# A change to a kernel

A Trainium2 kernel in raw Bass. Each change is traced through the code before it is run; then its result is given, and at the end why.

## The inputs

From the reference program:

~~~python
D_MODEL = 1024
BATCH = 1
SEQ = 512
DEPTH = 1
CONV_CH = D_MODEL
CONV_WIDTH = 31
HEAD_DIM = 64
N_Q_HEADS = 16
N_KV_HEADS = 2
GROUP = N_Q_HEADS // N_KV_HEADS
ATTN_W = N_Q_HEADS * HEAD_DIM
KV_W = N_KV_HEADS * HEAD_DIM
WINDOW = 128
BLOCK = 128
ROPE_THETA = 10000.0
PEER_HEADS = 8
N_KEYS = 128
N_EXPERTS = N_KEYS * N_KEYS
PEER_DKEY = 256
PEER_DHALF = PEER_DKEY // 2
PEER_TOPK = 16
PEER_CHUNK = 128
IN_COLS = 2 * CONV_CH + ATTN_W + 2 * KV_W + 2 * D_MODEL
EPS = 1e-6
NEG = -1e30
PLE_DIM = 256
D_FF = 2816
GLA_HEADS = 4
GLA_DK = 128
GLA_DV = 256
GLA_LOWRANK = 16
GLA_TAU = 16.0
GLA_CHUNK = 64
DSA_HEADS = 8
DSA_LATENT = 128
IDX_HEADS = 8
IDX_DIM = 64
TOPK_MAX = 256
Q_BLOCK = 128
REL_BUCKETS = 32
REL_MAX_DIST = 128
D_IN = sum(IN_SIZES)
_drawn_inputs = setup_inputs
def setup_inputs(seed=0):
    out = dict(first_inputs(seed))
    for name, value in second_inputs(seed + 1).items():
        if name != "x":
            out[name + "_2"] = value
    return out
def setup_inputs(seed=0):
    import zlib
    import numpy as np
    out = dict(_drawn_inputs(seed))
    spreads = {}
    factors = {'norm1_g': 4.358,
     'b_in': 5.183,
     'conv_b': 5.337,
     'conv_ln_g': 4.688,
     'conv_ln_b': 8.0,
     'attn_sinks': 8.0,
     'norm2_g': 5.932,
     'gla_alpha_b_2': 4.569,
     'gla_out_norm_2': 3.973,
     'ckv_norm_2': 6.699,
     'ffn2_norm_2': 3.331,
     'ple_norm_2': 6.674}
    for name, (base, spread) in spreads.items():
        noise = np.random.default_rng([zlib.crc32(name.encode()), seed]).standard_normal(out[name].shape)
        drawn = base * np.exp(spread * noise) if base else spread * noise
        out[name] = __import__('jax').numpy.asarray(drawn.astype(out[name].dtype))
    for name, factor in factors.items():
        out[name] = (out[name] * factor).astype(out[name].dtype)
    return out
~~~

## The kernel

This version passes the check below. Parts that the changes do not touch are left out, as marked.

~~~python
from contextlib import ExitStack
import numpy as np
import concourse.bass as bass
from concourse import mybir
F32 = mybir.dt.float32
BF16 = mybir.dt.bfloat16
F32R = mybir.dt.float32r
I32 = mybir.dt.int32
U32 = mybir.dt.uint32
ALU = mybir.AluOpType
ACT = mybir.ActivationFunctionType
AX = mybir.AxisListType
P = 128
S = 512
D = 1024
KT = D // P
NB = S // P
# ... lines 18 to 24 stand in the diff
DH = 8
SEL = 128
EPS = 1e-6
# ... lines 28 to 39 stand in the diff
    ("f2_in", 44), ("f2_out", 22), ("ple_proj", 2), ("ple_gate", 8),
]
START = {}
SLOTS = 0
for _name, _k in STREAM:
    START[_name] = SLOTS
    SLOTS += _k
COLS = [
    ("norm1", 8), ("b_glu", 16), ("b_q", 8), ("b_k", 2), ("b_gates", 16), ("conv_w", 8 * TAPS),
    ("conv_b", 8), ("ln_g", 8), ("ln_b", 8), ("norm2", 8), ("final1", 8), ("ffn1_n", 8),
# ... lines 50 to 58 left out
SQ = {"ident": 0, "mean": 128, "rot": 256, "iota": 384}
MAXD = 639
class Signal:
    def __init__(self, nc, ctx, name):
        self.sem = ctx.enter_context(nc.semaphore(name))
        self.n = 0
        self.first = 1
    def by_dma(self):
        self.first = 0
        return self
    def plan(self, k):
        base = self.n
        self.n += k
        return base
    def wait(self, e, value):
        e.wait_ge(self.sem, value + self.first)
def build(nc, a, out, stop=99, start=0):
    ctx = ExitStack()
    queues = {"pe": [], "act": [], "dve": [], "pool": [], "sp": []}
    def on(engine):
        def put(f):
            queues[engine].append(f)
            return f
        return put
    def sb(c, name, shape, dt=F32):
        return c.enter_context(nc.sbuf_tensor(name, shape, dt))
    def two_names(c, plain, rounded, shape):
        with ExitStack() as first:
            one = sb(first, plain, shape)
        return one, sb(c, rounded, shape, F32R)
# ... lines 89 to 91 left out
    def sig(name):
        if name not in signals:
            signals[name] = Signal(nc, ctx, "s_" + name)
        return signals[name]
    def tile(T, t):
        if isinstance(t, int):
            return T[:, t, :]
        return T[:, bass.ds(t, 1), :].rearrange("p a s -> p (a s)")
    def col(T, c):
        return T[:, c:c + 1] if isinstance(c, int) else T[:, bass.ds(c, 1)]
    def view(ap, *dims):
        return bass.AP(tensor=ap.tensor, offset=ap.offset, ap=[ap.ap[0], *[list(d) for d in dims]])
    X = sb(ctx, "x_res", [P, KT, S])
    H, Hh = two_names(ctx, "h_norm", "h_norm_hi", [P, KT, S])
    ring = sb(ctx, "ring", [P, RING, D])
# ... lines 107 to 110 left out
    PS = ctx.enter_context(nc.psum_tensor("ps", [P, 8, 512], F32))
# ... lines 112 to 114 left out
    iota = sq[:, SQ["iota"]:SQ["iota"] + P]
# ... lines 116 to 119 left out
    arrive = [ctx.enter_context(nc.semaphore(f"s_slot{r}")) for r in range(RING)]
    slot_done = sig("slot_done")
# ... lines 122 to 125 left out
    on("act")(lambda e: e.sem_inc(evac_act.sem, 4))
    on("dve")(lambda e: e.sem_inc(evac_dve.sem, 4))
# ... lines 128 to 130 left out
    on("dve")(lambda e: e.sem_inc(glu_done.sem, 2))
    glu_done.n = 2
    slot_done.n = 0
    @on("sp")
    def _(e):
        e.dma_start(cst[:, :], a["cols"]).then_inc(s_const.sem, 16)
        e.dma_start(X[:, :, :], a["xT"].rearrange("(k p) s -> p k s", p=P)).then_inc(s_const.sem, 16)
        e.dma_start(sq[:, :], a["squares"]).then_inc(s_const.sem, 16)
        for r in range(RING):
            e.dma_start(ring[:, r, :], a["stream"][r]).then_inc(arrive[r], 16)
        with e.Fori(1, total // RING) as i:
            for r in range(RING):
                slot_done.wait(e, (i - 1) * RING + r + 1)
                e.dma_start(ring[:, r, :], a["stream"][i * RING + r]).then_inc(arrive[r], 16)
        for n in range(total // RING * RING, total):
            slot_done.wait(e, n - RING + 1)
            e.dma_start(ring[:, n % RING, :], a["stream"][n]).then_inc(arrive[n % RING], 16)
    CONST_IN = 48
    s_held = sig("held")
    def held(e):
        e.sem_inc(s_held.sem, 1)
# ... lines 152 to 158 left out
            def f(e):
                e.drain().then_inc(phase.sem, 1)
                phase.wait(e, want)
            on(name)(f)
    def use_slot(e, n0, i, per, r):
        n = n0 + r
        e.wait_ge(arrive[n % RING], i * (16 * per // RING) + 16 * (n // RING + 1))
        return ring[:, n % RING, :]
    def tiles_of(slot):
        return slot.rearrange("p (k c) -> p k c", k=KT)
    s_hi, s_lo = sig("slot_hi"), sig("slot_lo")
    class Split:
        def __init__(self, m, name, first, count, buffers=RING):
            self.parts = sb(m, name, [P, buffers, 2, D], F32R)
            self.buffers = buffers
            self.base = s_hi.plan(count) - first
            s_lo.plan(count)
        def hi(self, e, i, per, n):
            b = n % self.buffers
            e.wait_ge(arrive[n % RING], i * (16 * per // RING) + 16 * (n // RING + 1))
            slot_done.wait(e, i * per + (n - self.buffers + 1))
            e.activation(self.parts[:, b, 0, :], ring[:, n % RING, :], ACT.Copy)\
                .then_inc(s_hi.sem, 1)
        def lo(self, e, i, per, n):
            b = n % self.buffers
            s_hi.wait(e, i * per + (n + self.base + 1))
            held(e)
            e.tensor_tensor(self.parts[:, b, 1, :], ring[:, n % RING, :],
                            self.parts[:, b, 0, :].bitcast(F32), ALU.subtract).then_inc(s_lo.sem, 1)
        def use(self, e, i, per, n):
            s_lo.wait(e, i * per + (n + self.base + 1))
            return [tiles_of(self.parts[:, n % self.buffers, v, :]) for v in range(2)]
        def lows(self, first, count):
            @on("pool")
            def _(e):
                self.loop(e, self.lo, first, count)
        def loop(self, e, f, first, count):
            if count >= 8:
                with e.Fori(0, count // 4) as i:
                    for r in range(4):
                        f(e, i, 4, first + r)
                first, count = first + count // 4 * 4, count % 4
# ... lines 201 to 207 stand in the diff
        n0 = START[name]
        fbase = free.n
        others = [(s, s.n) for s in (evac_act, evac_dve, glu_done)]
        def one(e, i, r):
            w = tiles_of(use_slot(e, n0, i, 4, r))
            free.wait(e, i * 4 + (fbase + r - 3))
            for k in range(KT):
                if first_wait and isinstance(i, int) and i == 0 and r == 0:
                    first_wait[0].wait(e, first_wait[1] + k + 1)
                m = e.matmul(PS[:, banks[r], :], w[:, k, :], rhs(k), start=k == 0, stop=k == KT - 1)
            m.then_inc(slot_done.sem, 1)
        @on("pe")
        def _(e):
            for s, v in others:
                s.wait(e, v)
            for r in range(min(4, n)):
                one(e, 0, r)
            if n >= 8:
                with e.Fori(1, n // 4) as i:
                    for r in range(4):
                        one(e, i, r)
        return n0
    def evacuate(engine, name, n, op, done, before=None, banks=(0, 1, 2, 3)):
        n0 = START[name]
        done.plan(n)
        @on(engine)
        def _(e):
            if before:
                before(e)
            def one(i, r):
                slot_done.wait(e, i * 4 + (n0 + r + 1))
# ... lines 239 to 249 left out
    def rms_norm(gain, dst=H, bank=7, ready=None, split=None):
        b_sq, b_mm, b_root, b_h, b_inv = (s_sq.plan(KT), s_sqmm.plan(KT), s_root.plan(1),
# ... lines 252 to 255 left out
        def _(e):
            for k in range(KT):
# ... lines 258 to 263 left out
                e.activation(norm_sq[:, k % 2, :], X[:, k, :], ACT.Square).then_inc(s_sq.sem, 1)
            s_sqmm.wait(e, b_mm + KT)
            if b_h:
                s_h.wait(e, b_h)
            e.activation(norm_r[:, :], PS[:, bank, :], ACT.Sqrt, bias=c_("eps")).then_inc(s_root.sem, 1)
            if split:
                for k in range(KT):
                    s_np.wait(e, b_np + k + 1)
                    e.activation(Hh[:, k, :], split[1][:, k % 4, :], ACT.Copy).then_inc(s_nh.sem, 1)
        @on("pe")
        def _(e):
            for k in range(KT):
                s_sq.wait(e, b_sq + k + 1)
                e.matmul(PS[:, bank, :], mean, norm_sq[:, k % 2, :], start=k == 0,
                         stop=k == KT - 1).then_inc(s_sqmm.sem, 1)
        @on("dve")
        def _(e):
# ... lines 281 to 283 left out
            if split:
                low, t = split
                for k in range(KT + 1):
# ... lines 287 to 290 left out
                    if k:
                        s_nh.wait(e, b_nh + k)
                        e.tensor_tensor(low[:, k - 1, :], t[:, (k - 1) % 4, :],
                                        Hh[:, k - 1, :].bitcast(F32), ALU.subtract).then_inc(s_h.sem, 1)
# ... lines 295 to 299 left out
    def finish(last=None):
# ... lines 301 to 313 left out
        seeded = [x.sem for x in signals.values() if x.first]
        queues["pool"].insert(0, lambda e: [e.sem_inc(x, 1) for x in seeded + [go]])
# ... lines 316 to 325 left out
    def glu(name, pairs, tmp, act, func, value, first_wait, split=None, low=None):
        n0 = START[name]
# ... lines 328 to 336 left out
        def _(e):
            for s, v in others:
                s.wait(e, v)
            def one(e, i, r):
                for j in range(2):
# ... lines 342 to 353 left out
                    m.then_inc(slot_done.sem, 1)
# ... lines 355 to 367 left out
        def _(e):
            def one(e, i, r):
                slot_done.wait(e, i * 4 + (n0 + 2 * r + 2))
                glu_gate.wait(e, i * 2 + (b_gate + r + 1))
                value(e, i * 2 + r, PS[:, 2 * r + 1, :], tmp[:, r, :]).then_inc(glu_done.sem, 1)
            loop(e, one)
# ... lines 374 to 378 left out
    def mixer1():
# ... lines 380 to 390 left out
        Sb = sb(m, "scores", [P, 2, NB, 2 * P])
# ... lines 392 to 395 left out
        bv = sb(m, "b_v", [P, P])
# ... lines 397 to 400 left out
        def _(e):
            e.dma_start(rb[:, :].bitcast(I32), a["positions"].partition_broadcast(P)).then_inc(s_in.sem, 16)
            e.dma_start(M[:, :, :], a["band_mask"]).then_inc(s_in.sem, 16)
            e.dma_start(sinks[:, :], a["sinks"].partition_broadcast(P)).then_inc(s_in.sem, 16)
            e.dma_start(bv[:, :], a["b_v"].partition_broadcast(P)).then_inc(s_in.sem, 16)
            s_const.wait(e, CONST_IN)
        s_zero = sig("m1_zero")
        @on("pool")
        def _(e):
            e.memset(U[:, :, 0:TAPS - 1], 0.0)
            e.memset(kz[:, :, :], 0.0)
            e.memset(V[:, 0, :], 0.0).then_inc(s_zero.sem, 1)
        on("pe")(lambda e: s_const.wait(e, CONST_IN))
        on("dve")(lambda e: s_const.wait(e, CONST_IN))
        b_h = rms_norm("norm1")
# ... lines 416 to 441 left out
        def _(e):
            for n, dst in enumerate((sin, cos)):
                s_ang.wait(e, n + 1)
                e.activation(dst[:, :], dst[:, :], ACT.Sin).then_inc(s_trig.sem, 1)
# ... lines 446 to 482 left out
        def _(e):
            for j in range(2):
                slot_done.wait(e, n_kv + j + 1)
                e.activation(O[:, j, :], PS[:, j, :], ACT.Identity, bias=c_("b_k", j))\
                    .then_inc(evac_act.sem, 1)
        @on("pool")
        def _(e):
            s_trig.wait(e, 2)
            for j in range(2):
                evac_act.wait(e, e_act + j + 1)
                e.tensor_tensor(qr[:, j, :], O[:, j, :], cos[:, :], ALU.mult).then_inc(s_kc.sem, 1)
# ... lines 494 to 529 left out
        def _(e):
# ... lines 531 to 539 left out
            def one(g, t, it, b):
# ... lines 541 to 553 left out
                for h in range(2):
                    s_ex.wait(e, t * 2 + (h + 1))
                    for c in range(2 * NB):
                        bank = (0 if h else 4) + c // 4
# ... lines 558 to 574 left out
        def _(e):
            s_kz.wait(e, 4)
            def one(g, t, it, b):
                s_qr.wait(e, t)
                e.tensor_tensor(ra[:, :], tile(Q, t), cos[:, :], ALU.mult).then_inc(s_aqc.sem, 1)
            tiles_loop(e, one)
        @on("dve")
        def _(e):
            def one(g, t, it, b):
# ... lines 584 to 588 left out
                e.tensor_tensor(qr[:, b, :], ra[:, :], rb[:, :], ALU.add).then_inc(s_qr.sem, 1)
                for h in range(2):
                    s_sc.wait(e, t * 2 + (h + 1))
                    mx, nm, ds = st[:, h, 0, :], st[:, h, 1, :], st[:, h, 2, :]
# ... lines 593 to 602 left out
                    e.tensor_scalar(ds, nm, col(sinks, t * 2 + h), None, ALU.add).then_inc(s_sm.sem, 1)
# ... lines 604 to 622 left out
        def _(e):
            def gate(t, j):
                slot_done.wait(e, t * 2 + (n_g + j + 1))
                e.activation(tile(G, t * 2 + j), PS[:, 7, :], ACT.Identity, bias=cd("b_gates", t * 2 + j))\
                    .then_inc(evac_act.sem, 1)
            def one(g, t, it, b):
# ... lines 629 to 636 left out
                for h in range(2):
                    s_tr.wait(e, t * 2 + (h + 1))
                    s_pv.wait(e, t * 2)
                    bank = 0 if h else 4
# ... lines 641 to 644 left out
                e.activation(tile(O, t), PS[:, 2, :], ACT.Copy).then_inc(s_oe.sem, 1)
# ... lines 646 to 648 left out
        def _(e):
            e.drain()
            with e.Fori(0, 2 * KT) as i:
                e.activation(tile(G, i), tile(G, i), ACT.Sigmoid).then_inc(s_sg.sem, 1)
# ... lines 653 to 658 left out
        def _(e):
            s_sg.wait(e, 2 * KT)
            with e.Fori(0, KT) as i:
                evac_act.wait(e, i + (ao + 1))
                e.tensor_tensor(tile(H, i), tile(H, i), tile(G, i + KT), ALU.mult).then_inc(s_ao.sem, 1)
# ... lines 664 to 666 left out
        def _(e):
            e.drain().then_inc(s_y.sem, 1)
            s_mu.wait(e, 1)
            for c in range(KT):
                e.tensor_tensor(Y[:, c, :], Y[:, c, :], PS[:, 5, :], ALU.subtract).then_inc(s_xc.sem, 1)
# ... lines 672 to 701 left out
        def merge(e, t, bank):
            e.tensor_tensor(tile(G, t), bank, tile(G, t), ALU.mult)
            e.drain()
            s_ao.wait(e, t + 1)
            return e.tensor_tensor(tile(Q, t), tile(G, t), tile(H, t), ALU.add)
        evacuate("dve", "conv_out", KT, merge, evac_dve)
        pe_gemm("w_out", KT, lambda k: Q[:, k, :], (evac_dve, merged), free=evac_dve)
        evac_add("w_out", KT)
        barrier()
# ... lines 711 to 724 stand in the diff
        raw = sb(sc, "peer_scores", [P, 8, NKEY])
# ... lines 726 to 731 stand in the diff
        idx, idxf = sb(sc, "top_index", [P, 8, TOPK], U32), sb(sc, "top_index_f", [P, 8, TOPK])
        best = sb(sc, "best", [P, NB, TOPK])
        pos = sb(sc, "best_pos", [P, NB, TOPK], U32)
        pa, pb = sb(sc, "pos_row", [P, NB, TOPK], U32), sb(sc, "pos_col", [P, NB, TOPK], U32)
        gsum = sb(sc, "gate_sum", [P, NB * PH])
# ... lines 737 to 786 stand in the diff
                for c in range(n):
                    e.max(vals[:, c, 0:8], values(c))
                e.drain()
                for c in range(n):
                    e.max_index(index[:, c, 0:8], vals[:, c, 0:8], values(c))
                    e.match_replace(left[:, c, :], vals[:, c, 0:8], values(c), TAKEN)
                e.drain()
                for c in range(n):
# ... lines 795 to 833 left out
        def _(e):
# ... lines 835 to 846 left out
            for v in range(3):
                s_tt.wait(e, v + 1)
                e.tensor_copy(TT[:, v, :] if v < 2 else gate_row[:, :], PS[:, v, :]).then_inc(s_tabT.sem, 1)
            e.tensor_copy(iota_b[:, :], iota)
            for v in range(3):
                e.drain()
                e.tensor_copy(gp[:, v, :], gate_row[:, :])
                e.drain()
                if v < 2:
                    e.tensor_tensor(gate_row[:, :], gate_row[:, :], gp[:, v, :], ALU.subtract)
        @on("act")
        def _(e):
            s_gx.wait(e, 1)
            v = T[:, 2, :, :]
            e.activation(v, v, ACT.Exp).then_inc(s_ge.sem, 1)
        @on("pe")
        def _(e):
            s_tab.wait(e, 1)
            s_qe.wait(e, 2 * PH)
            for v in range(3):
                for n in range(NB):
                    mm = e.transpose(PS[:, v, n * P:(n + 1) * P], T[:, v, n, :], ident)
# ... lines 869 to 993 stand in the diff
    def ffn(n):
        m = ExitStack()
        F = [sb(m, f"ffn{n}_hidden_{v}", [P, FT, S], F32R) for v in ("hi", "lo")]
        low = sb(m, f"ffn{n}_x_lo", [P, KT, S], F32R)
        tmp = sb(m, f"ffn{n}_tmp", [P, 4, S])
        n0, nd = START[f"f{n}_in"], START[f"f{n}_out"]
        split = Split(m, f"ffn{n}_slots", n0, 3 * FT)
        split.lows(n0, 3 * FT)
        on("act")(lambda e: [split.hi(e, 0, 4, n0 + r) for r in range(2)])
        b_h = rms_norm(f"ffn{n}_n", split=(low, tmp))
        first = glu_done.n
        def hidden(e, p, bank, t):
            e.tensor_tensor(t, bank, t, ALU.mult)
# ... lines 1007 to 1013 left out
        def _(e):
            def slot(i, r, first_, last):
                glu_done.wait(e, i * 4 + (first + r + 1))
                w = split.use(e, i, 4, nd + r)
                x = [tile(F[v], i * 4 + r) for v in range(2)]
                for d in range(KT):
                    if first_ and d < 4:
                        glu_done.wait(e, first + FT)
                    mm = product3(e, PS[:, d, :], w, d, x, first_, last)
                mm.then_inc(slot_done.sem, 1)
# ... lines 1024 to 1033 left out
        def _(e):
            slot_done.wait(e, nd + FT)
            for d in range(KT):
                e.scalar_tensor_tensor(out=X[:, d, :], in0=PS[:, d, :], scalar=0.5, in1=X[:, d, :],
                                       op0=ALU.mult, op1=ALU.add).then_inc(evac_dve.sem, 1)
# ... lines 1039 to 1041 left out
    def mixer2():
# ... lines 1043 to 1062 left out
        def _(e):
            e.dma_start(alw, a["alpha_w"]).then_inc(s_in.sem, 16)
            e.dma_start(lmask[:, :, :], a["level_mask"]).then_inc(s_in.sem, 16)
            e.dma_start(tri[:, :], a["causal"]).then_inc(s_in.sem, 16)
        b_h = rms_norm("mix_n")
# ... lines 1068 to 1072 left out
        on("dve")(lambda e: e.sem_inc(s_acc.sem, 2))
# ... lines 1074 to 1077 left out
        def _(e):
            s_h.wait(e, b_h + KT)
# ... lines 1080 to 1088 left out
            mm.then_inc(slot_done.sem, 1)
            for j in range(6):
# ... lines 1091 to 1093 left out
                mm.then_inc(slot_done.sem, 1)
# ... lines 1095 to 1113 left out
        def _(e):
            slot_done.wait(e, nh + 1)
            e.activation(gaT, PS[0:16, 0, :], ACT.Copy).then_inc(s_hd.sem, 1)
            e.activation(iw[:, :, :].rearrange("p n h -> p (n h)"), PS[:, 1, 0:32], ACT.Copy,
                         scale=8 ** -0.5).then_inc(s_hd.sem, 1)
            for j, dst in enumerate([ikT] + [iqT[:, t, :] for t in range(4)] + [ckvT[:, :]]):
                slot_done.wait(e, nh + j + 2)
                e.activation(dst, PS[:, 2 + j, :], ACT.Copy).then_inc(s_hd.sem, 1)
# ... lines 1122 to 1193 left out
        def _(e):
            with e.Fori(0, 2) as i:
                for r in range(4):
                    slot_done.wait(e, i * 4 + (n_qk + r + 1))
                    e.activation(tile(qk, i * 4 + r), PS[:, r, :], ACT.Copy,
                                 scale=1.0 if r % 2 else P ** -0.5).then_inc(evac_act.sem, 1)
# ... lines 1200 to 1215 left out
        def _(e):
            for c in range(2):
                slot_done.wait(e, nv + 4 * c + 4)
                for n in range(NB):
                    e.activation(v[:, n, c * 512:(c + 1) * 512], PS[:, 4 * c + n, :], ACT.Copy)\
                        .then_inc(evac_act.sem, 1)
# ... lines 1222 to 1289 left out
        def _(e):
            s_la.wait(e, 1)
            with e.Fori(0, GH) as h:
# ... lines 1293 to 1340 left out
                for n in range(1, NB - 1):
                    e.drain()
                    ins = e.scalar_tensor_tensor(
# ... lines 1344 to 1350 left out
                for n in range(NB):
                    ins = e.tensor_scalar(ot[:, n, :], PS[:, 4 + n // 2, (n % 2) * GDV:(n % 2 + 1) * GDV],
# ... lines 1353 to 1372 left out
        def _(e):
            def gate(h, r):
                slot_done.wait(e, h * 8 + (nw + r + 1))
                e.activation(tile(wide, h * 8 + r), PS[:, 6 + r % 2, :], ACT.Copy)\
                    .then_inc(evac_act.sem, 1)
# ... lines 1378 to 1410 left out
        LO = [0, P, 3 * P, 6 * P, 10 * P]
# ... lines 1412 to 1417 left out
        BS = sb(ds_, "bias_and_selection", [P, 10 * P])
        L = sb(ds_, "dsa_logits", [P, 10 * P])
# ... lines 1420 to 1434 left out
        def _(e):
# ... lines 1436 to 1451 left out
            with e.Fori(0, 2) as i:
                for r in range(4):
                    h = i * 4 + r
                    d_nm.wait(e, h + 1)
                    for n in range(NB):
                        seg = L[:, LO[n]:LO[n + 1]]
                        ins = e.activation(seg, seg, ACT.Exp, bias=dst_[:, 0, n:n + 1],
# ... lines 1459 to 1466 left out
        def _(e):
# ... lines 1468 to 1473 left out
            with e.Fori(0, DH) as h:
# ... lines 1475 to 1479 left out
                for n in range(NB):
                    ins = e.tensor_tensor(BS[:, LO[n]:LO[n + 1]],
# ... lines 1482 to 1486 left out
        def _(e):
# ... lines 1488 to 1493 left out
            with e.Fori(0, 2) as i:
                for r in range(4):
# ... lines 1496 to 1510 left out
                    mm.then_inc(slot_done.sem, 1)
# ... lines 1512 to 1530 left out
        def _(e):
# ... lines 1532 to 1536 left out
            with e.Fori(0, 2) as i:
                for r in range(4):
# ... lines 1539 to 1542 left out
                    for n in range(NB):
                        ins = e.scalar_tensor_tensor(
                            out=L[:, LO[n]:LO[n + 1]], in0=PS[:, LB[n], OFF[n]:OFF[n] + (n + 1) * P],
                            scalar=P ** -0.5, in1=BS[:, LO[n]:LO[n + 1]], op0=ALU.mult, op1=ALU.add)
                    ins.then_inc(d_l.sem, 1)
                    e.drain()
                    for n in range(NB):
                        ins = e.tensor_reduce(dst_[:, 0, n:n + 1], L[:, LO[n]:LO[n + 1]], AX.X,
                                              ALU.max, negate=True)
                    ins.then_inc(d_nm.sem, 1)
# ... lines 1553 to 1556 left out
                    for n in range(NB):
                        seg = L[:, LO[n]:LO[n + 1]]
                        ins = e.tensor_scalar(seg, seg, dst_[:, 2, n:n + 1], None, ALU.mult)
                    ins.then_inc(d_nrm.sem, 1)
                    slot_done.wait(e, i * 4 + (ng + r + 1))
# ... lines 1562 to 1578 left out
    def ple():
# ... lines 1580 to 1588 left out
        def _(e):
            s_pin.wait(e, 16)
            for j in range(2):
# ... lines 1592 to 1598 left out
                mm.then_inc(slot_done.sem, 1)
        @on("act")
        def _(e):
            for t in range(KT):
                slot_done.wait(e, npj + t // 4 + 1)
                e.activation(pp[:, t, :], PS[:, t % 7, :], ACT.Copy).then_inc(s_pp.sem, 1)
        b_h = rms_norm("ple_n")
        on("pe")(lambda e: s_pp.wait(e, KT))
        pe_gemm("ple_gate", KT, lambda k: H[:, k, :], (s_h, b_h))
        g0 = evac_act.n
# ... lines 1609 to 1612 left out
        def _(e):
            e.drain()
            for t in range(KT):
                evac_act.wait(e, g0 + t + 1)
                e.tensor_tensor(gt[:, t, :], gt[:, t, :], pp[:, t, :], ALU.mult)
                e.drain()
                e.tensor_tensor(X[:, t, :], X[:, t, :], gt[:, t, :], ALU.add).then_inc(s_pl.sem, 1)
# ... lines 1620 to 1630 left out
def tiles(w, K=KT):
    n = w.shape[1] // P
    return w.reshape(K, P, n, P).transpose(2, 1, 0, 3).reshape(n, P, K * P)
def columns(v):
    return v.reshape(-1, P).T
def stream_parts(i):
    w_in = i["w_in"][0]
    val, gate, q, k, v, gates = (w_in[:, s:e] for s, e in (
        (0, 1024), (1024, 2048), (2048, 3072), (3072, 3200), (3200, 3328), (3328, 5376)))
    yield "glu", np.stack([tiles(gate), tiles(val)], 1).reshape(16, P, D)
    yield "q", tiles(q)
    yield "kv", tiles(np.concatenate([k[:, :64], k[:, :64], k[:, 64:], k[:, 64:], v], 1))
    yield "gates", tiles(gates)
    yield "attn_o", tiles(i["w_attn_o"][0])
    yield "conv_out", tiles(i["w_conv_out"][0])
# ... lines 1646 to 1652 stand in the diff
            yield f"u{q_}", u[q_ * JQ:(q_ + 1) * JQ]
        yield f"v{q_}", v[q_].reshape(JQ, P, D)
def stream_parts2(i):
    for n in (1, 2):
        w = i[f"ffn{n}_w_in_2"][0]
        yield f"f{n}_in", np.stack([tiles(w[:, :FT * P]), tiles(w[:, FT * P:])], 1).reshape(-1, P, D)
        yield f"f{n}_out", i[f"ffn{n}_w_out_2"][0].reshape(FT, P, D)
    w = i["mix_w_in_2"][0]
    at = np.cumsum([0, 512, 512, 1024, 1024, 16, 1024, 128, 512, 64, 8, 2048])
    gq, gk, gv, gr, ga, dq, dkv, iq, ik, iw, gates = (w[:, s:e] for s, e in zip(at[:-1], at[1:]))
    yield "misc", tiles(np.concatenate([ga, iw, np.zeros((D, P - 24), np.float32)], 1))
    yield "ik", tiles(np.concatenate([ik, ik], 1))
    yield "iq", tiles(iq)
    yield "dkv", tiles(dkv)
    yield "gqk", np.stack([tiles(gq), tiles(gk)], 1).reshape(8, P, D)
# ... lines 1668 to 1674 left out
def level_masks():
    s_, t_ = np.arange(P)[:, None], np.arange(P)[None]
# ... lines 1677 to 1742 left out
~~~

## The check

Each version is built for the chip and then run in the instruction-level simulator with its race detector on. The run must end, and the outputs must be finite and agree with the reference within bounds. A version can fail by a data race, a semaphore race, a deadlock, NaN or inf, wrong values, a read of memory that it has not written, or a refusal by the build. The simulator fills memory that was never written with NaN and refuses most reads of bytes that still belong to an earlier tile.

## Change 1, to the kernel above

~~~diff
--- before.py
+++ after.py
@@ -18,7 +18,7 @@
 TAPS = 31
 HEADS, HD = 16, 64
 PH, NKEY, TOPK = 8, 128, 16
-NQ = 4
+NQ = 8
 JQ = NKEY // NQ
 FT = 2816 // P
 GH, GDV = 4, 256
@@ -28,12 +28,14 @@
 NEG = -1e30
 TAKEN = -3e38
 RING = 4
+THREE = ((0, 0), (0, 1), (1, 0))
 TWO_PI = 6.283185307179586
 MAGIC = 12582912.0
 STREAM = [
     ("glu", 16), ("q", 8), ("kv", 3), ("gates", 16), ("attn_o", 8), ("conv_out", 8), ("w_out", 8),
-    ("peer_q_u0", 48), ("u1", 32), ("v0", 32), ("u2", 32), ("v1", 32), ("u3", 32),
-    ("v2", 32), ("v3", 32),
+    ("peer_q_u0", 32), ("u1", 16),
+    *[(f"{kind}{q_ + 2 * (kind == 'u')}", 16) for q_ in range(6) for kind in "vu"],
+    ("v6", 16), ("v7", 16),
     ("f1_in", 44), ("f1_out", 22),
     ("misc", 1), ("ik", 1), ("iq", 4), ("dkv", 1), ("gqk", 8), ("gv", 8), ("wide2", 32),
     ("gla_out", 8), ("dsa_out", 8), ("mix_out", 8),
@@ -201,7 +203,7 @@
             for r in range(count):
                 f(e, 0, 4, first + r)
     def product3(e, psum, w, k, x, start, stop):
-        for v, (a_, b_) in enumerate(((0, 0), (0, 1), (1, 0))):
+        for v, (a_, b_) in enumerate(THREE):
             mm = e.matmul(psum, w[a_][:, k, :], x[b_], start=start and v == 0, stop=stop and v == 2)
         return mm
     def pe_gemm(name, n, rhs, first_wait=None, free=evac_act, banks=(0, 1, 2, 3)):
@@ -711,14 +713,11 @@
         m.close()
     def peer():
         m = ExitStack()
-        A0 = sb(m, "experts_0", [P, JQ, S])
+        low = sb(m, "peer_x_lo", [P, KT, S], F32R)
+        A, A_lo = two_names(m, "experts", "experts_lo", [P, 2 * JQ, S])
         TT = sb(m, "picks_T", [P, 2, S])
         gate_row = norm_r
-        gp = sb(m, "gate_parts", [P, 3, S], BF16)
-        iota_b = sb(m, "iota_bf16", [P, P], BF16)
-        hot_i = sb(m, "key1_one_hot", [P, 2, 16, P], BF16)
-        hot_e = sb(m, "key2_one_hot", [P, 16, JQ], BF16)
-        hot_j = sb(m, "gate_at_key2", [P, 2, 3, 16, JQ], BF16)
+        split = Split(m, "peer_slots", START["peer_q_u0"], START["f1_in"] - START["peer_q_u0"], 2)
         sc = ExitStack()
         keysT = sb(sc, "sub_keys_T", [P, 2 * PH, NKEY])
         qh = sb(sc, "peer_q", [P, 2, S])
@@ -726,6 +725,8 @@
         work = sb(sc, "scores_left", [P, 8, NKEY])
         cand = sb(sc, "sums", [P, NB, TOPK * TOPK])
         cand2 = sb(sc, "sums_left", [P, NB, TOPK * TOPK])
+        with ExitStack() as only_norm:
+            normed = sb(only_norm, "normed", [P, 4, S])
         eq_a, eq_b = sb(sc, "row_hot", [P, NB * TOPK, TOPK]), sb(sc, "col_hot", [P, NB * TOPK, TOPK])
         T = sb(sc, "picks", [P, 3, NB, PH * TOPK])
         top = sb(sc, "top", [P, 8, TOPK])
@@ -737,50 +738,51 @@
         s_keys = sig("peer_keys").by_dma()
         s_qe, s_psc, s_top, s_u = [sig("peer_" + x) for x in ("q_out", "scores", "top", "u_out")]
         on("act")(lambda e: e.dma_start(keysT[:, :, :], a["keysT"]).then_inc(s_keys.sem, 16))
-        b_h = rms_norm("norm2")
         nq = START["peer_q_u0"]
+        on("act")(lambda e: split.hi(e, 0, 4, nq))
+        split.lows(nq, 33)
+        b_h = rms_norm("norm2", split=(low, normed))
         def heads_loop(e, one):
             with e.Fori(0, PH // 2) as i:
                 for b in range(2):
                     one(i, i * 2 + b, b)
         on("pe")(lambda e: (s_keys.wait(e, 16), s_h.wait(e, b_h + KT)))
+        x = lambda k: (Hh[:, k, :], low[:, k, :])
         @on("pe")
         def _(e):
             def product(bank, w):
                 for k in range(KT):
-                    mm = e.matmul(PS[:, bank, :], w[:, k, :], H[:, k, :], start=k == 0, stop=k == KT - 1)
+                    mm = product3(e, PS[:, bank, :], w, k, x(k), k == 0, k == KT - 1)
                 mm.then_inc(slot_done.sem, 1)
             def one(i, h, b):
-                def scores(c):
+                for c in range(2):
+                    w = split.use(e, i, 8, nq + 4 * b + c)
+                    s_qe.wait(e, h * 2)
+                    product(c, w)
+                for c in range(2):
                     s_qe.wait(e, h * 2 + (c + 1))
                     s_top.wait(e, h)
                     for n in range(NB):
                         mm = e.matmul(PS[:, 2 + c, n * P:(n + 1) * P], qh[:, c, n * P:(n + 1) * P],
                                       tile(keysT, h * 2 + c), start=True, stop=True)
                     mm.then_inc(s_psc.sem, 1)
-                for c in range(2):
-                    w = tiles_of(use_slot(e, nq, i, 12, 6 * b + c))
-                    s_qe.wait(e, h * 2)
-                    product(c, w)
-                for r in range(4):
-                    if r in (0, 1):
-                        scores(r)
-                    w = tiles_of(use_slot(e, nq, i, 12, 6 * b + 2 + r))
-                    s_u.wait(e, h * 4)
-                    product(4 + r, w)
+                    w = split.use(e, i, 8, nq + 4 * b + 2 + c)
+                    s_u.wait(e, h * 2)
+                    product(4 + c, w)
             heads_loop(e, one)
         @on("act")
         def _(e):
             def one(i, h, b):
                 for c in range(2):
-                    slot_done.wait(e, i * 12 + (nq + 6 * b + c + 1))
+                    split.hi(e, i, 8, nq + 4 * b + c + 1)
+                    slot_done.wait(e, i * 8 + (nq + 4 * b + c + 1))
                     s_psc.wait(e, h * 2)
                     e.activation(qh[:, c, :], PS[:, c, :], ACT.Copy).then_inc(s_qe.sem, 1)
-                for r in range(4):
-                    slot_done.wait(e, i * 12 + (nq + 6 * b + 3 + r))
-                    e.activation(tile(A0, h * 4 + r), PS[:, 4 + r, :], ACT.Gelu).then_inc(s_u.sem, 1)
+                for r in range(2):
+                    split.hi(e, i, 8, nq + 4 * b + 3 + r)
+                    slot_done.wait(e, i * 8 + (nq + 4 * b + 3 + r))
+                    e.activation(tile(A, h * 2 + r), PS[:, 4 + r, :], ACT.Gelu).then_inc(s_u.sem, 1)
             heads_loop(e, one)
-        s_u.plan(JQ)
         @on("dve")
         def _(e):
             def top16(values, left, vals, index, n):
@@ -869,125 +871,211 @@
                 mm.then_inc(s_tt.sem, 1)
         on("act")(lambda e: s_tt.wait(e, 3))
         sc.close()
-        A1 = sb(m, "experts_1", [P, JQ, S])
-        A = [A0, A1]
-        s_hot, s_wm, s_g, s_ve = [sig("w_" + x) for x in ("one_hot", "product", "gated", "v_out")]
-        on("pe")(lambda e: e.sem_inc(s_wm.sem, 4))
+        gp = sb(m, "gate_parts", [P, 3, S], BF16)
+        iota_b = sb(m, "iota_bf16", [P, P], BF16)
+        hot_i = sb(m, "key1_one_hot", [P, 2, 16, P], BF16)
+        hot_e = sb(m, "key2_one_hot", [P, 16, JQ], BF16)
+        hot_j = sb(m, "gate_at_key2", [P, 2, 3, 16, JQ], BF16)
+        G_hi = sb(m, "gated_hi", [P, JQ, S], F32R)
+        s_hot, s_wm, s_g, s_ve, s_gh, s_gl = [sig("w_" + x_) for x_ in (
+            "one_hot", "product", "gated", "v_out", "gated_hi", "gated_lo")]
+        GROUPS = S // 16
+        on("pe")(lambda e: e.sem_inc(s_wm.sem, 2))
         on("dve")(lambda e: e.sem_inc(s_g.sem, 2))
-        s_wm.n, s_g.n = 4, 2
-        u_ready, g_ready = {0: s_u.n}, {}
-        def u_slot(e, q, base, i, r):
-            w = tiles_of(use_slot(e, START[f"u{q}"], i, 4, r))
-            s_u.wait(e, i * 4 + (base + r - 1))
+        class Group:
+            def __init__(self, q0, o):
+                self.q0, self.o = q0, o
+                self.A = A[:, q0 % 2 * JQ:(q0 % 2 + 1) * JQ, :]
+                self.A_lo = A_lo[:, q0 % 2 * JQ:(q0 % 2 + 1) * JQ, :]
+            def at(self, per, x_):
+                return self.o * (2 * per) + x_ + per * self.q0
+        def slot_parts(e, n0, o, i, r):
+            s_lo.wait(e, o * 64 + i * 4 + (n0 + r + split.base + 1))
+            return [split.parts[:, (n0 + r) % 2, v, :] for v in range(2)]
+        def u_slot(e, u, n0, i, r):
+            w = [tiles_of(p_) for p_ in slot_parts(e, n0, u.o, i, r)]
+            s_u.wait(e, u.at(JQ, i * 4 + (r - 1)))
             for k in range(KT):
-                mm = e.matmul(PS[:, 4 + r % 2, :], w[:, k, :], H[:, k, :], start=k == 0,
-                              stop=k == KT - 1)
+                mm = product3(e, PS[:, 4 + r % 2, :], w, k, x(k), k == 0, k == KT - 1)
             mm.then_inc(slot_done.sem, 1)
-        def v_slot(e, q, base, dh, i, r, first, last):
-            n0 = START[f"v{q}"]
-            n = n0 + r
-            e.wait_ge(arrive[n % RING], dh * 64 + i * 16 + 16 * (n // RING + 1))
-            w = ring[:, n % RING, :].rearrange("p (j c) -> p j c", j=2)
+        def v_slot(e, v, n0, s_):
+            dh, t = s_ // 8, s_ % 8
+            w = slot_parts(e, n0, v.o, 0, s_)
+            if dh == 0:
+                s_gl.wait(e, v.at(JQ, 2 * t + 2))
             for j in range(2):
+                g_ = (G_hi[:, 2 * t + j, :], v.A_lo[:, 2 * t + j, :])
                 for d in range(4):
-                    if first and r == 0 and j == 0:
-                        s_ve.wait(e, dh * 4 + base)
-                    mm = e.matmul(PS[:, d, :], w[:, j, d * P:(d + 1) * P],
-                                  tile(A[q % 2], i * 8 + (2 * r + j)),
-                                  start=first and r == 0 and j == 0, stop=last and r == 3 and j == 1)
+                    if t == 0 and j == 0:
+                        s_ve.wait(e, v.at(8, d + 1 if dh else 0))
+                    at = j * (D // 2) + d * P
+                    for y, (a_, b_) in enumerate(THREE):
+                        mm = e.matmul(PS[:, d, :], w[a_][:, at:at + P], g_[b_],
+                                      start=t == 0 and j == 0 and y == 0,
+                                      stop=t == 7 and j == 1 and y == 2)
             mm.then_inc(slot_done.sem, 1)
-        def w_group(e, bw, bg, g, r):
-            s_g.wait(e, g + (bg - 1))
+        def w_group(e, w, g, parity):
+            s_g.wait(e, w.at(GROUPS, g + 1))
+            s_hot.wait(e, w.at(GROUPS, g + 1))
             for u in range(16):
-                if u % 4 == 0:
-                    s_hot.wait(e, g * 4 + (bw + u // 4 + 1))
                 for v in range(3):
-                    mm = e.matmul(PS[:, 6 + r % 2, u * JQ:(u + 1) * JQ], hot_i[:, r % 2, u, :],
-                                  hot_j[:, r % 2, v, u, :], start=v == 0, stop=v == 2)
-                if u % 4 == 3:
-                    mm.then_inc(s_wm.sem, 1)
-        def hot_and_gate(e, q, bw, bwm, g, r):
+                    mm = e.matmul(PS[:, 6 + parity, u * JQ:(u + 1) * JQ], hot_i[:, parity, u, :],
+                                  hot_j[:, parity, v, u, :], start=v == 0, stop=v == 2)
+            mm.then_inc(s_wm.sem, 1)
+        def one_hots(e, w, g, parity):
             s0 = g * 16
-            tj = TT[:, 1, bass.ds(s0, 16)].unsqueeze(2).broadcast_to([P, 16, JQ])
-            e.tensor_tensor(hot_e[:, :, :], tj,
-                            view(iota[:, q * JQ:(q + 1) * JQ], [0, 16], [1, JQ]), ALU.is_equal)
-            e.drain()
-            s_wm.wait(e, g * 4 + (bwm - 4))
-            for v in range(3):
-                e.tensor_tensor(hot_j[:, r % 2, v, :, :], hot_e[:, :, :],
-                                gp[:, v, bass.ds(s0, 16)].unsqueeze(2).broadcast_to([P, 16, JQ]),
-                                ALU.mult)
-            for u in range(16):
-                ins = e.tensor_scalar(hot_i[:, r % 2, u, :], iota_b[:, :],
-                                      TT[:, 0, bass.ds(s0 + u, 1)], None, ALU.is_equal)
-                if u % 4 == 3:
-                    ins.then_inc(s_hot.sem, 1)
-            s_wm.wait(e, g * 4 + (bwm + 4))
-            At = A[q % 2][:, :, bass.ds(s0, 16)]
-            e.tensor_tensor(At, PS[:, 6 + r % 2, :].rearrange("p (s j) -> p j s", j=JQ), At,
-                            ALU.mult).then_inc(s_g.sem, 1)
-        def window(kind, q, wq):
-            bu, bv = s_u.n, s_ve.n
-            if wq is not None:
-                bw, bwm, bg = s_hot.plan(128), s_wm.plan(128), s_g.plan(32)
-                g_ready[wq] = s_g.n
-            if kind == "u":
-                s_u.plan(JQ)
-                u_ready[q] = s_u.n
-                @on("pe")
-                def _(e):
-                    with e.Fori(0, JQ // 4) as i:
-                        for r in range(4):
-                            u_slot(e, q, bu, i, r)
-                            if wq is not None:
-                                w_group(e, bw, bg, i * 4 + r, r)
-                @on("act")
-                def _(e):
-                    with e.Fori(0, JQ // 4) as i:
-                        for r in range(4):
-                            slot_done.wait(e, i * 4 + (START[f"u{q}"] + r + 1))
-                            e.activation(tile(A[q % 2], i * 4 + r), PS[:, 4 + r % 2, :], ACT.Gelu)\
-                                .then_inc(s_u.sem, 1)
-                if wq is not None:
-                    @on("dve")
-                    def _(e):
-                        s_u.wait(e, u_ready[wq])
-                        with e.Fori(0, 8) as i:
-                            for r in range(4):
-                                hot_and_gate(e, wq, bw, bwm, i * 4 + r, r)
-            else:
-                s_ve.plan(8)
-                @on("pe")
-                def _(e):
-                    s_g.wait(e, g_ready[q])
-                    with e.Fori(0, 2) as dh:
-                        def body(i, first, last):
-                            for r in range(4):
-                                v_slot(e, q, bv, dh, i, r, first, last)
-                                if wq is not None:
-                                    w_group(e, bw, bg, dh * 16 + i * 4 + r, r)
-                        body(0, True, False)
-                        with e.Fori(1, 3) as i:
-                            body(i, False, False)
-                        body(3, False, True)
-                @on("dve")
-                def _(e):
-                    if wq is not None:
-                        s_u.wait(e, u_ready[wq])
-                    with e.Fori(0, 2) as dh:
-                        if wq is not None:
-                            with e.Fori(0, 4) as i:
-                                for r in range(4):
-                                    hot_and_gate(e, wq, bw, bwm, dh * 16 + i * 4 + r, r)
-                        slot_done.wait(e, dh * 16 + (START[f"v{q}"] + 16))
-                        for d in range(4):
-                            e.tensor_tensor(tile(X, dh * 4 + d), PS[:, d, :], tile(X, dh * 4 + d),
-                                            ALU.add).then_inc(s_ve.sem, 1)
+            first_key = w.o * (2 * JQ) + w.q0 * JQ
+            e.drain()
+            e.tensor_tensor(hot_e[:, :, :],
+                            TT[:, 1, bass.ds(s0, 16)].unsqueeze(2).broadcast_to([P, 16, JQ]),
+                            iota_b[:, bass.ds(first_key, JQ)].unsqueeze(1).broadcast_to([P, 16, JQ]),
+                            ALU.is_equal)
+            e.drain()
+            s_wm.wait(e, w.at(GROUPS, g + 1))
+            held(e)
+            e.tensor_tensor(hot_i[:, parity, :, :],
+                            TT[:, 0, bass.ds(s0, 16)].unsqueeze(2).broadcast_to([P, 16, P]),
+                            view(iota_b[:, :], [0, 16], [1, P]), ALU.is_equal)
+            e.tensor_tensor(hot_j[:, parity, :, :, :],
+                            view(hot_e[:, 0, :], [0, 3], [1, 16 * JQ])
+                            .rearrange("p v (s j) -> p v s j", j=JQ),
+                            gp[:, :, bass.ds(s0, 16)].unsqueeze(3).broadcast_to([P, 3, 16, JQ]),
+                            ALU.mult).then_inc(s_hot.sem, 1)
+        def gate(e, w, g, parity):
+            s_wm.wait(e, w.at(GROUPS, g + 3))
+            held(e)
+            At = w.A[:, :, bass.ds(g * 16, 16)]
+            e.tensor_tensor(At, PS[:, 6 + parity, 0:16 * JQ].rearrange("p (s j) -> p j s", j=JQ),
+                            At, ALU.mult).then_inc(s_g.sem, 1)
+        def g_hi(e, v, j):
+            s_g.wait(e, v.at(GROUPS, GROUPS + 2))
+            e.activation(G_hi[:, j, :], v.A[:, j, :], ACT.Copy).then_inc(s_gh.sem, 1)
+        def g_lo(e, v, j):
+            s_gh.wait(e, v.at(JQ, j + 1))
+            held(e)
+            e.tensor_tensor(v.A_lo[:, j, :], v.A[:, j, :], G_hi[:, j, :].bitcast(F32),
+                            ALU.subtract).then_inc(s_gl.sem, 1)
+        class Window:
+            def __init__(self, kind, q0, w0=None, g0=0, per_slot=1, early=False, ahead=None):
+                self.kind, self.q0, self.w0, self.g0 = kind, q0, w0, g0
+                self.per, self.early, self.ahead = per_slot, early, ahead
+                self.n0 = START[f"{kind}{q0}"]
+            def groups(self, s_):
+                if self.w0 is None or (self.early and s_ == 15):
+                    return []
+                n = 2 * self.per if self.early and s_ == 14 else self.per
+                return [(self.per * s_ + t, (self.per * s_ + t) % 2) for t in range(n)]
+            def beside(self, e, o, f, i, r, regular):
+                if self.w0 is None:
+                    return
+                w = Group(self.w0, o)
+                if regular:
+                    for g, parity in self.groups(r):
+                        f(e, w, i * (4 * self.per) + (self.g0 + g), parity)
+                else:
+                    for g, parity in self.groups(4 * i + r):
+                        f(e, w, self.g0 + g, parity)
+            def steps(self, e, body):
+                with e.Fori(0, 3) as i:
+                    for r in range(4):
+                        body(i, r, True)
+                for r in range(4):
+                    body(3, r, False)
+            def pe(self, e, o):
+                q = Group(self.q0, o)
+                if self.kind == "u":
+                    def body(i, r, regular):
+                        u_slot(e, q, self.n0, i, r)
+                        self.beside(e, o, w_group, i, r, regular)
+                    self.steps(e, body)
+                else:
+                    for s_ in range(16):
+                        v_slot(e, q, self.n0, s_)
+                        self.beside(e, o, w_group, s_ // 4, s_ % 4, False)
+            def next_hi(self, e, o, i, r):
+                n = self.n0 + r + 1
+                if n == START["f1_in"]:
+                    return
+                e.wait_ge(arrive[n % RING], o * 256 + i * 16 + 16 * (n // RING + 1))
+                slot_done.wait(e, o * 64 + i * 4 + (n - 1))
+                e.activation(split.parts[:, n % 2, 0, :], ring[:, n % RING, :], ACT.Copy)                    .then_inc(s_hi.sem, 1)
+            def next_lo(self, e, o, i, r):
+                n = self.n0 + r + 1
+                if n == START["f1_in"]:
+                    return
+                s_hi.wait(e, o * 64 + i * 4 + (n + split.base + 1))
+                held(e)
+                e.tensor_tensor(split.parts[:, n % 2, 1, :], ring[:, n % RING, :],
+                                split.parts[:, n % 2, 0, :].bitcast(F32), ALU.subtract)                    .then_inc(s_lo.sem, 1)
+            def parts(self, e, o, i, r, regular, weights, gated):
+                weights(e, o, i, r)
+                s_ = None if regular else 4 * i + r
+                if self.kind == "v" and s_ < 7:
+                    for j in range(2):
+                        gated(e, Group(self.q0, o), 2 * s_ + 2 + j)
+                if s_ == 15 and self.ahead is not None:
+                    for j in range(2):
+                        gated(e, Group(self.ahead, o), j)
+            def act(self, e, o):
+                q = Group(self.q0, o)
+                if self.kind == "u":
+                    def body(i, r, regular):
+                        self.parts(e, o, i, r, regular, self.next_hi, g_hi)
+                        slot_done.wait(e, o * 64 + i * 4 + (self.n0 + r + 1))
+                        e.activation(tile(q.A, i * 4 + r), PS[:, 4 + r % 2, :], ACT.Gelu)                            .then_inc(s_u.sem, 1)
+                    self.steps(e, body)
+                else:
+                    for s_ in range(16):
+                        self.parts(e, o, s_ // 4, s_ % 4, False, self.next_hi, g_hi)
+            def pool(self, e, o):
+                if self.kind == "u":
+                    self.steps(e, lambda i, r, regular:
+                               self.parts(e, o, i, r, regular, self.next_lo, g_lo))
+                else:
+                    for s_ in range(16):
+                        self.parts(e, o, s_ // 4, s_ % 4, False, self.next_lo, g_lo)
+            def dve(self, e, o):
+                if self.w0 is not None:
+                    s_u.wait(e, Group(self.w0, o).at(JQ, JQ))
+                if self.kind == "u":
+                    def body(i, r, regular):
+                        for f in (one_hots, gate):
+                            self.beside(e, o, f, i, r, regular)
+                    self.steps(e, body)
+                else:
+                    for s_ in range(16):
+                        if self.w0 is not None:
+                            self.beside(e, o, one_hots, s_ // 4, s_ % 4, False)
+                        if s_ in (8, 15):
+                            dh = int(s_ == 15)
+                            slot_done.wait(e, o * 64 + (self.n0 + 8 * dh + 8))
+                            for d in range(4):
+                                e.tensor_tensor(X[:, dh * 4 + d, :], PS[:, d, :],
+                                                X[:, dh * 4 + d, :], ALU.add).then_inc(s_ve.sem, 1)
+                        if self.w0 is not None:
+                            self.beside(e, o, gate, s_ // 4, s_ % 4, False)
                     e.drain()
         on("pe")(lambda e: s_tabT.wait(e, 3))
-        for kind, q, wq in (("u", 1, 0), ("v", 0, 1), ("u", 2, None), ("v", 1, 2), ("u", 3, None),
-                            ("v", 2, 3), ("v", 3, None)):
-            window(kind, q, wq)
+        HALF = GROUPS // 2
+        before = [Window("u", 1, 0, 0, 2, early=True, ahead=0)]
+        middle = []
+        for q0 in range(2):
+            middle += [Window("v", q0, q0 + 1),
+                       Window("u", q0 + 2, q0 + 1, HALF, early=True, ahead=q0 + 1)]
+        after = [Window("v", 6, 7, 0, 2, early=True, ahead=7), Window("v", 7)]
+        for name in ("pe", "act", "dve", "pool"):
+            def windows(e, name=name):
+                def run(w, o):
+                    {"pe": w.pe, "act": w.act, "dve": w.dve, "pool": w.pool}[name](e, o)
+                for w in before:
+                    run(w, 0)
+                with e.Fori(0, 3) as o:
+                    for w in middle:
+                        run(w, o)
+                for w in after:
+                    run(w, 0)
+            on(name)(windows)
+        s_ve.n = NQ * 8
         rms_norm("final1", dst=X, ready=(s_ve, s_ve.n - KT))
         barrier()
         m.close()
@@ -1646,7 +1734,7 @@
     yield "w_out", tiles(i["w_out"][0])
     u = i["peer_u"][0].reshape(NKEY, NKEY, KT, P).transpose(1, 3, 2, 0).reshape(NKEY, P, D)
     pq = tiles(i["w_peer_q"][0]).reshape(PH, 2, P, D)
-    yield "peer_q_u0", np.concatenate([pq, u[:JQ].reshape(PH, 4, P, D)], 1).reshape(48, P, D)
+    yield "peer_q_u0", np.concatenate([pq, u[:JQ].reshape(PH, 2, P, D)], 1).reshape(32, P, D)
     v = i["peer_v"][0].reshape(NKEY, NQ, JQ // 2, 2, 2, D // 2).transpose(1, 4, 2, 0, 3, 5)
     for q_ in range(NQ):
         if q_:
~~~

### Trace

1. Hunks in order.
- NQ becomes 8, so JQ becomes 16. STREAM is re-cut into 16-slot u/v entries, and THREE is named.
- peer() gains `low`, `A`/`A_lo` (two names over one allocation), `split` with 2 buffers, and `normed`. The gate and one-hot tiles move after `sc.close()`, and `G_hi` is added.
- The head loop uses three-product matmuls on banks 0,1 and 4,5, with `split.hi` on act and `split.lows` on pool.
- The window loops are rewritten as Group and Window. They use semaphores s_u, s_wm, s_hot, s_g, s_gh, s_gl, s_ve, s_hi, s_lo and slot_done, and banks 0-3, 4-5, 6-7.
- stream_parts now yields 32 slots for `peer_q_u0`.

2. Stream numbers. The entries before peer sum to 16+8+3+16+8+8+8 = 67, so `peer_q_u0` starts at 67. Then u1=99, v0=115, u2=131, v1=147, u3=163, and so on to v6=307, v7=323, f1_in=339. The old total was 48+7·32=272 and the new one is 32+16+192+32=272. One middle trip covers v,u,v,u = 64 slots, which matches `o * 64`. That is 16 arrivals per ring buffer, which matches `o * 256`.

3. Space. The old late set was A0 64 + A1 64 + TT 4 + gp 3 + iota 0.25 + hot_i 8 + hot_e 1 + hot_j 6 = 150.25 KiB. The new one is low 16 + A 64 + TT 4 + split 16 + 3 + 0.25 + 8 + 0.5 + 3 + G_hi 32 = 146.75 KiB. The early set is 100 KiB plus an `sc` of about 45 KiB. Both stay below what already fitted.

4. Do tiles placed over `sc` clash with it? gp and iota_b lie on keysT. DVE writes gp after `s_tt.wait(e, v + 1)`, which follows the last PE score reads, and matmuls complete in program order. G_hi lies over the score tiles. It is first written after `s_g.wait(e, v.at(GROUPS, GROUPS + 2))`, far behind their last use.

5. Group handshakes. The seed is 2 and g is the global group. `w_group` waits s_g ≥ g+1, so group g-2 is gated and bank 6+parity is free. `one_hots` waits s_wm ≥ g+1, so group g-2 has been multiplied and hot_i/hot_j[parity] are free. `gate` waits g+3, so group g is done. Groups in u1: slots 0..13 give 28, and slot 14 gives 4, total 32. In v0 there are 16, then u2 with g0=16 gives 14 + 2. Counts agree. hot_e has one buffer, but `e.drain()` precedes and follows its write.

6. Operands. hot_j uses three free dims ([3,16,16]) on each side, which fits the three 3-D patterns the Trainium skill gives for tensor_tensor. The one-hot values and iota up to 127 are exact in bf16. TensorE alone touches the weights; pool touches only SBUF in `next_lo` and `g_lo`.

7. Can PE and DVE block each other in a v window at s_=8? PE waits `s_ve` for d+1 adds before reusing bank d. DVE does one_hots for group 8 (needing groups up to 6), then waits slot_done n0+8, which PE has already given, and adds. Its gate for group 8 comes after, so both proceed. At s_=15 DVE waits slot n0+15, which does not depend on gate 15.

8. Is G_hi overwritten too early? In v6, s_=15, act passes `slot_done.wait(... n - 1)`, so slots through s_=14 are done. It writes G_hi[0], G_hi[1], last read at s_=8, while PE may read G_hi[14], G_hi[15]. At v7, s_=0, the same wait covers all of v6 before G_hi[2], G_hi[3]. `g_lo` subtracts in place over A after s_gh, and v_slot waits s_gl ≥ 16q+2t+2. The A half is rewritten by a gelu only after the u slot's matmul, which PE runs after the v window.

9. How many hi/lo steps does peer execute? Before the windows: one `split.hi(nq)` plus 4 per head × 8 = 33, matching `split.lows(nq, 33)`. Each of the 15 windows (u1, 12 middle, v6, v7) runs `next_hi` 16 times, 240 in all. The plan is `START["f1_in"] - START["peer_q_u0"]` = 272 = 33 + 239, so exactly one call must be skipped, by
`if n == START["f1_in"]: return`.

10. Does that guard fire? `n = self.n0 + r + 1`, and for v the caller passes `s_ // 4, s_ % 4`, so r is 0..3. In v7, s_=15 gives i=3, r=3, n = 323+4 = 327, not 339. The step from 327 to 339 lives in `i * 16` and `i * 4`. No window has n=339. The guard is dead for act and pool alike.

11. Does the extra call hang? Act waits `arrive[327 % 4]` at 48 + 16·82 = 1360, which equals 16·85, the arrival of slot 339; SP issues that after slot 335 is done. It waits slot_done at 12 + 326 = 338, and v7's slot 337 finishes. So it runs, copies ffn weights into peer's buffer 1 and increments s_hi. Pool's `next_lo` does the same for s_lo. Both counts leave peer at 273 instead of 272, and PE never consumes the extra part.

12. Consequence in ffn(1). No other Split is printed before peer. The plans are relative in any case: its base is one peer plan on, so `lo` of slot 339 waits s_hi for the 273rd step past peer's base. The dead guard has already supplied that step. After the barrier pool may read `self.parts[:, b, 0, :]` with b=339%4=3 while act's `split.hi` is still writing it. Every later lo(n) is likewise ordered only after hi(n-1). `use` is one early too: PE may read the lo part of slot 339 before pool writes it. `held(e)` only increments a semaphore and does not wait. The barrier precedes both new accesses, so it does not order them.

13. Could another line order them? The printed `lo` has just the s_hi wait (it lacks even an arrive wait). Act and pool are separate engines, which the Trainium skill says synchronise only through semaphores. Nothing closes it.

14. Ranking. Inside peer the handshakes traced hold. The off-by-one is certain and is first met at the start of ffn1: pool's read of the hi part is unordered with act's write, followed by PE's read of the lo part. If pool wins outright, the same fault would show as a read of an unwritten tile. Act's copy should start promptly, while pool first sets up a loop, so an unordered overlapping access is the likelier report. The forecast is a data race.

Verdict before the run: it fails with a data race (chance of passing: 4 in 100).

### Result

The version failed with a data race.

~~~text
RaceCondition: Single-core race (core 0)
READ(ffn1_slots) without proper synchronization with prior op WRITE(ffn1_slots) which is Activation instruction #768, but this READ is only synchronized with Activation instructions through #767.
Prior Instruction I-12487 : ACT Activation wait:S[s_slot_done]>=337 out=[dt.float32r@ffn1_slots_set+6144:[[8192, 128], [1, 1024]]] in=[dt.float32@ring_set+3072:[[4096, 128], [1, 1024]], 0, 1, 0] func=ActivationFunctionType.Copy  update:S[s_slot_hi]++1
Current Instruction I-17974 :  PL TensorTensor out=[dt.float32r@ffn1_slots_set+7168:[[8192, 128], [1, 1024]]] in=[dt.float32@ring_set+3072:[[4096, 128], [1, 1024]], dt.float32@ffn1_slots_set+6144:[[8192, 128], [1, 1024]]] op=AluOpType.subtract  update:S[s_slot_lo]++1
~~~

## Trying a fix

Steps 9 to 13 found this fault. The ACT write to ffn1_slots+6144 with S[s_slot_done]>=337 is slot 339 in buffer 3 (339-4+1, plus the seed 1). The PL subtract reads it, ordered only through Activation #767, one short of #768. Both dead guards need `4 * i`.

~~~diff
--- before.py
+++ after.py
@@ -995,5 +995,5 @@
             def next_hi(self, e, o, i, r):
                 n = self.n0 + r + 1
-                if n == START["f1_in"]:
+                if isinstance(i, int) and n + 4 * i == START["f1_in"]:
                     return
                 e.wait_ge(arrive[n % RING], o * 256 + i * 16 + 16 * (n // RING + 1))
@@ -1002,5 +1002,5 @@
             def next_lo(self, e, o, i, r):
                 n = self.n0 + r + 1
-                if n == START["f1_in"]:
+                if isinstance(i, int) and n + 4 * i == START["f1_in"]:
                     return
                 s_hi.wait(e, o * 64 + i * 4 + (n + split.base + 1))
~~~

At v7's last slot i and r are both 3, so 327 + 12 = 339 and both guards return. The v6 window reaches only 323, and middle windows at most 179. Peer then gives 33 + 239 = 272 steps to s_hi and s_lo, as planned, and ffn1's waits count its own steps. Loop variables are excluded by `isinstance`. The remaining risk is a later race or wrong values that the first error hid. Chance of passing: 86 in 100.

The patched version passed the check.

The patched version passed, so the run confirms that both guards now return at slot 339 and the check met no second fault behind the race; it was not run on a chip. No run tested the two hunks apart. The patch cures the fault: it removes the stray hi and lo steps and adds no wait, and it gives up no overlap and no part of the change.

## Why change 1 failed

Where every increment of the semaphore is 1, as here, a wait for at least a count orders a reader behind its producer only if each increment that it does not count is ordered after the wait or after the increments that it counts; a stray earlier one releases each later wait one step early. The rule follows from the code's counts and the skill's statement that engines synchronise only through semaphores. Before the change peer used no Split, so no stray step of its own preceded ffn1's plan. On a chip, Pool could subtract a stale or half-written hi part.

The trace in hindsight. Steps 9 to 12 decided it, and their counts hold, as do the 1360 arrival and the 338 slot_done wait in step 11.

Step 6 is false in "TensorE alone touches the weights": Activation reads `ring` and writes `split.parts[:, n % 2, 0, :]`, and Pool reads both and writes part 1. The fault lies on that very path.

The first result settles step 12's doubt about Pool's read in buffer 3. PE's early read of the lo part is not named by the message; in the patched version, with the count at 272, `use` waits for its own step. Step 4's placement of gp and `G_hi` over the earlier tiles rests partly on left-out lines.

To carry over. When a loop passes its position as an outer index and a remainder, evaluate an end-of-stream guard at the last call with both parts, and compare the semaphore increments made with the count from which the next user of that semaphore starts its plan.
